# A change to a kernel

A Trainium2 kernel in raw Bass. Each change is traced through the code before it is run; then its result is given, and at the end why.

## The inputs

From the reference program:

~~~python
D_MODEL = 1024
BATCH = 1
SEQ = 256
DEPTH = 2
MIX_WIDTH = D_MODEL
GROUP_WIDTH = MIX_WIDTH // 4
HEAD_DIM = 64
H_A = GROUP_WIDTH // HEAD_DIM
H_IDX = 4
D_IDX = 64
TOPK_MAX = 256
H_B = GROUP_WIDTH // HEAD_DIM
MLA_Q_RANK = 256
MLA_KV_RANK = 128
MLA_NOPE = 64
MLA_ROPE = 32
MLA_V = 64
ROPE_THETA = 10000.0
H_C = GROUP_WIDTH // HEAD_DIM
S5_GROUP_CH = 16
S5_GROUPS = GROUP_WIDTH // S5_GROUP_CH
S5_STATE = 64
REL_BUCKETS = 32
REL_MAX_DIST = 128
PEER_HEADS = 8
PEER_KEYS = 128
PEER_N = PEER_KEYS * PEER_KEYS
PEER_DKEY = 256
PEER_TOPK = 16
PEER_CHUNK = 128
Q_BLOCK = 128
EPS = 1e-6
IN_SIZES = (H_A * HEAD_DIM, H_A * HEAD_DIM, H_A * HEAD_DIM,
            H_IDX * D_IDX, D_IDX, H_IDX,
            MLA_Q_RANK, MLA_KV_RANK, MLA_ROPE,
            H_C * HEAD_DIM, H_C * HEAD_DIM, H_C * HEAD_DIM, H_C,
            GROUP_WIDTH)
IN_WIDTH = sum(IN_SIZES)
kernel_name = "hybrid_dsa_mla_fox_s5_peer_block"
~~~

The reference program's inputs, by name, type and shape:

~~~text
x: float32 [1, 256, 1024]
c: float32 [1, 1024]
positions: int32 [1, 256]
rel_bias: float32 [32, 4]
ada_w: float32 [2, 1024, 6144]
ada_b: float32 [2, 6144]
norm1_g: float32 [2, 1024]
w_in: float32 [2, 1024, 2536]
mla_q_norm_g: float32 [2, 256]
mla_kv_norm_g: float32 [2, 128]
mla_w_uq: float32 [2, 256, 384]
mla_w_ukv: float32 [2, 128, 512]
fox_b_f: float32 [2, 4]
s5_A_re: float32 [2, 16, 64]
s5_A_im: float32 [2, 16, 64]
s5_log_dt: float32 [2, 16]
s5_B_re: float32 [2, 16, 64, 16]
s5_B_im: float32 [2, 16, 64, 16]
s5_C_re: float32 [2, 16, 16, 64]
s5_C_im: float32 [2, 16, 16, 64]
s5_D: float32 [2, 256]
s5_w_glu: float32 [2, 256, 256]
s5_b_glu: float32 [2, 256]
group_norm_g: float32 [2, 1024]
w_out: float32 [2, 1024, 1024]
norm2_g: float32 [2, 1024]
peer_w_q: float32 [2, 1024, 2048]
peer_subkeys1: float32 [2, 128, 128]
peer_subkeys2: float32 [2, 128, 128]
peer_u: float32 [2, 16384, 1024]
peer_v: float32 [2, 16384, 1024]
final_g: float32 [1024]
~~~

## The kernel

This version passes the check below. Parts that the changes do not touch are left out, as marked.

~~~python
from contextlib import ExitStack
import numpy as np
import concourse.bass as bass
from concourse import mybir
F32 = mybir.dt.float32
F32R = mybir.dt.float32r
I32 = mybir.dt.int32
U32 = mybir.dt.uint32
ALU = mybir.AluOpType
ACT = mybir.ActivationFunctionType
AX_X = mybir.AxisListType.X
P = 128
DEPTH = 2
D = 1024
KT = D // P
T = 256
TT = T // P
GW = 256
HEADS = 4
HD = 64
KV_RANK = 128
NOPE = 64
ROPE = 32
EPS = 1e-6
TOPK = 64
BUCKETS = 32
MAX_DIST = 128
# ... lines 28 to 31 left out
KEYS = 128
BIG = 1.0e30
TAKEN = -3.0e38
BLOCK = KT * P
RING = 4
SPLIT = 4
# ... lines 38 to 40 left out
PERM = [0, 2, 1, 3]
MIX_BLOCKS = ["du0", "du1", "B0", "iq0", "iq1", "ik", "aq0", "aq1", "ak0", "ak1", "B1", "av0", "av1",
              "cq0", "cq1", "ckv", "kr", "fq0", "fq1", "fk0", "fk1", "fv0", "fv1", "UQ", "UKV"]
ADA = 6 * KT
PQ = 2 * PH
MIX = len(MIX_BLOCKS) + KT
# ... lines 47 to 53 stand in the diff
POOL_LOWS = PQ + FIRST_LATE + SPLIT
DVE_LOWS = EARLY - POOL_LOWS
QUADS = T // 4
LATE = KEYS - SPLIT
# ... lines 58 to 76 left out
def columns(sizes):
    at, out = 0, {}
# ... lines 79 to 82 left out
CONST_AT, N_CONST = columns([("ident", P), ("ones", P), ("iota", P),
                             ("freq", 3), ("phase", 3), ("mul", 3), ("thr", BUCKETS - 1), ("neghalf", TT)])
MIXC_AT, N_MIXC = columns([("utri", TT * T), ("causal", P + T), ("time", T)])
SMALL_AT, N_SMALL = columns([("n1g", KT), ("n2g", KT), ("adab", ADA), ("qg", 2), ("kvg", 1), ("gng", KT), ("lre", NS5),
                             ("lim", NS5), ("ldt", NS5), ("D", 2), ("bglu", 2), ("iwcf", KT * 8), ("bf", HEADS),
                             ("sk1", P), ("sk2", P)])
VEC_AT, N_VEC = columns([("c", KT), ("fg", KT), ("rel", BUCKETS * HEADS)])
INV2PI = float(np.float32(1 / (2 * np.pi)))
TWOPI = 6.283185
PI = 3.1415925
MAGIC = 12582912.0
C1 = 6.28125
C2 = float(np.float32(np.round((2 * np.pi - C1) * 2 ** 20) / 2 ** 20))
C3 = float(np.float32(2 * np.pi - C1 - C2))
# ... lines 97 to 100 left out
        a, at = (k, CONST_AT) if name in CONST_AT else (km, MIXC_AT)
# ... lines 102 to 114 left out
    scale = (NOPE + ROPE) ** -0.5
# ... lines 116 to 120 left out
    thr = [b if b < exact else int(np.ceil(exact * (MAX_DIST / exact) ** ((b - exact) / (BUCKETS - exact)) - 1e-9))
           for b in range(1, BUCKETS)]
# ... lines 123 to 125 left out
def build(nc, stream, s5w, consts, mixc, small, vec, pos, x_in, out):
    with ExitStack() as ctx:
        def sb(name, shape, dt=F32):
            return ctx.enter_context(nc.sbuf_tensor(name, shape, dt))
        def sem(name):
            return ctx.enter_context(nc.semaphore(name))
        base = (nc.sbuf_base + 31) // 32 * 32
        ctx.enter_context(nc.sbuf_tensor("slab", [P, 20480], F32))
        def at_byte(name, at, shape, dt=F32):
            return nc.alloc_sbuf_tensor_at(name, [P] + shape, dt, offset=base + at, align_bytes=32)
        KB = 1024
        ring = at_byte("ring", 0, [RING, BLOCK])
        split_hi = at_byte("split_hi", 16 * KB, [SPLIT, BLOCK], F32R)
        split_lo = at_byte("split_lo", 32 * KB, [SPLIT, BLOCK], F32R)
        tables = at_byte("tables", 16 * KB, [HEADS * (P + T) + 3 * T])
        KM = at_byte("KM", 26 * KB, [N_MIXC])
        s5raw = at_byte("s5raw", 32 * KB, [1024])
# ... lines 143 to 150 left out
        ada_ring = at_byte("ada_ring", 56 * KB, [2, BLOCK])
        pick = at_byte("pick", 64 * KB, [3, T])
        res = at_byte("res", 67 * KB, [TT, 3, P])
        ada_acc = at_byte("ada_acc", 64 * KB, [BLOCK])
# ... lines 155 to 157 left out
        t5 = tables[:, 0:HEADS * (P + T)].rearrange("p (q s) -> p q s", q=HEADS)
        rope = tables[:, HEADS * (P + T):].rearrange("p (r t) -> p r t", r=3)
        xT = sb("xT", [P, KT, T])
        grid = sb("grid", [P, KEYS * T])
        K = sb("K", [P, N_CONST])
        S = sb("S", [P, DEPTH, N_SMALL])
        V = sb("V", [P, N_VEC])
        mod2 = sb("mod2", [P, DEPTH, ADA])
        tiny = sb("tiny", [P, 216])
        g3 = grid[:, :].rearrange("p (a t) -> p a t", a=KEYS)
        def g(at, *shape):
            n = int(np.prod(shape))
            v = grid[:, at:at + n]
            if len(shape) == 2:
                v = v.rearrange("p (a b) -> p a b", a=shape[0])
            if len(shape) == 3:
                v = v.rearrange("p (a b c) -> p a b c", a=shape[0], b=shape[1])
            return v
# ... lines 176 to 189 left out
        sq = g(5696, KT, T)
        soft = g(5696, 2, HEADS, T)
        phase = g(8192, NS5 * T)
# ... lines 193 to 215 left out
        rstd = g(31488, T)
# ... lines 217 to 233 left out
        siluc = tn(KT)
        sc1 = tn(KT)
        sc2 = tn(KT)
        dt5, lr5, th5, mag5, phi5, phh5, phl5, ta5, tb5, tc5, cre5, cim5 = [tn(NS5) for _ in range(12)]
# ... lines 238 to 253 left out
        drel_hi = at_byte("drel_hi", 71 * KB, [(BUCKETS - 1) * HEADS], F32R)
        drel_lo = at_byte("drel_lo", 71 * KB + 512, [(BUCKETS - 1) * HEADS])
# ... lines 256 to 258 left out
        vc = at_byte("vc", 74 * KB, [TT, PH, PK])
        idxf = at_byte("idxf", 75 * KB, [PH, 2, PK])
        icf = at_byte("icf", 76 * KB, [2, PH, PK])
        icu = at_byte("icu", 77 * KB, [PH, PK], U32)
# ... lines 263 to 276 stand in the diff
                return KM[:, MIXC_AT[name][0]:MIXC_AT[name][1]]
            return K[:, CONST_AT[name][0]:CONST_AT[name][1]]
        def small_of(l, name):
            return S[:, l, SMALL_AT[name][0]:SMALL_AT[name][1]]
        ident, ones, iota = const("ident"), const("ones"), const("iota")
        utri = const("utri").rearrange("p (j t) -> p j t", j=TT)
        causal = const("causal")
        bank = ctx.enter_context(nc.psum_tensor("bank", [P, 8, 512], F32))
# ... lines 285 to 290 left out
        const_in, small_in, vec_in, pos_in, x_loaded = (sem(n) for n in ("const_in", "small_in", "vec_in", "pos_in", "x_loaded"))
        slot_filled = [sem(f"slot_filled{i}") for i in range(RING)]
        block_used = sem("block_used")
        s5w_in = sem("s5w_in")
# ... lines 295 to 297 left out
        rope_arg, rope_sin, rope_ready = sem("rope_arg"), sem("rope_sin"), sem("rope_ready")
        s5_exp, s5_lr, s5_mag, trig_arg, trig_ready, trig_arg2 = (sem(n) for n in ("s5_exp", "s5_lr", "s5_mag", "trig_arg", "trig_ready", "trig_arg2"))
# ... lines 300 to 305 left out
        logits_ready, logits_taken, max_ready, probs_ready = (sem(n) for n in ("logits_ready", "logits_taken", "max_ready", "probs_ready"))
        pt_ready, pt_taken, pv_done, pv_taken = sem("pt_ready"), sem("pt_taken"), sem("pv_done"), sem("pv_taken")
        yss_ready, yrs_ready, yn_ready = sem("yss_ready"), sem("yrs_ready"), sem("yn_ready")
        kr_ready = sem("kr_ready")
        gate_max, gate_exp, picked, pick_ready = sem("gate_max"), sem("gate_exp"), sem("picked"), sem("pick_ready")
        a_ready, gelu_done = sem("a_ready"), sem("gelu_done")
        hot_ready, g_ready, w_ready, late_done = sem("hot_ready"), sem("g_ready"), sem("w_ready"), sem("late_done")
        hot_step, column_ready = sem("hot_step"), sem("column_ready")
# ... lines 314 to 320 stand in the diff
        ada_filled = [sem(f"ada_filled{i}") for i in range(2)]
        hi_ready, lo_ready, late_lo, h_split = sem("hi_ready"), sem("lo_ready"), sem("late_lo"), sem("h_split")
# ... lines 323 to 346 stand in the diff
                    for j in range(RING):
                        sp.wait_ge(used, i * RING + (base + j + 1))
# ... lines 349 to 358 stand in the diff
                if l + 1 == DEPTH:
# ... lines 360 to 381 stand in the diff
                    gp.tensor_tensor(yrs[:, n % 2:n % 2 + 1], yss[:, n % 2:n % 2 + 1], const("neghalf")[:, 0:1],
                                     ALU.pow).then_inc(yrs_ready, 1)
                e0 = early_at(l)
                def low(i, j):
                    pool.wait_ge(hi_ready, i * SPLIT + (l * EARLY + j + 1))
                    gp.tensor_tensor(split_lo[:, j, :], ring[:, (e0 + j) % RING, :], split_hi[:, j, :].bitcast(F32), ALU.subtract)\
                        .then_inc(lo_ready, 1)
# ... lines 389 to 391 left out
        def out_rows(act, l, n, take):
# ... lines 393 to 397 left out
            for k in range(2):
                last = nc.scalar.activation(ynT[:, kt0 + k, i * P:i * P + P], t[:, k * P:k * P + P], ACT.Copy,
                                            scale=small_of(l, "gng")[:, kt0 + k:kt0 + k + 1])
            last.then_inc(act_taken, 1)
        @block.scalar
        def _(act):
            steps = [0]
            def link(ins):
                steps[0] += 1
                ins.then_inc(act_step, 1)
                act.wait_ge(act_step, steps[0])
# ... lines 409 to 415 left out
            def root(l, name, n, dst):
                nc.scalar.activation(dst, take(l, name), ACT.Sqrt, bias=epst[:, 0:1], scale=1.0 / n).then_inc(act_taken, 1)
            def squares(ready, l):
                for m in range(KT):
                    if ready is x_done:
                        act.wait_ge(x_done, l * KT + m + 1)
                    nc.scalar.activation(sq[:, m, :], xT[:, m, :], ACT.Square).then_inc(sq_ready, 1)
            act.wait_ge(vec_in, 16)
            act.wait_ge(zero_ready, 1)
# ... lines 425 to 466 stand in the diff
                    copy(l, f"iq{i}", iq[:, i, :])
                act.wait_ge(trig_arg, l + 1)
                nc.scalar.activation(sinT, phase, ACT.Sin, scale=TWOPI).then_inc(trig_ready, 1)
                act.wait_ge(trig_arg2, l + 1)
                nc.scalar.activation(cosT, tmp, ACT.Sin, scale=-TWOPI).then_inc(trig_ready, 1)
                copy(l, "ik", ik)
                act.wait_ge(s5_lr, l + 1)
                nc.scalar.activation(mag5, lr5, ACT.Exp).then_inc(s5_mag, 1)
# ... lines 475 to 601 left out
                for p in range(LATE_PAIRS):
# ... lines 603 to 615 left out
                    if n < T:
                        ins = nc.scalar.activation(g3[:, a0:a0 + 2, n:T], both[:, :, n:T], ACT.Gelu_apprx_tanh)
                    ins.then_inc(gelu_done, 1)
                act.wait_ge(w_done, l + 1)
                late = e0 + EARLY
# ... lines 621 to 637 left out
        def _(dve):
            v = nc.vector
            steps = [0]
            def link(ins):
                steps[0] += 1
                ins.then_inc(dve_step, 1)
                dve.wait_ge(dve_step, steps[0])
# ... lines 645 to 657 left out
            link(v.tensor_tensor(drel[:, :], V[:, r0 + HEADS:r0 + BUCKETS * HEADS], V[:, r0:r0 + (BUCKETS - 1) * HEADS], ALU.subtract))
            v.tensor_scalar(dist[:, 0:P], posf[:, 0:P], posc[:, 0:1], -1.0, ALU.subtract, ALU.mult)
            v.tensor_scalar(dist[:, P:P + T], posf, posc[:, 1:2], -1.0, ALU.subtract, ALU.mult)
            link(v.tensor_copy(drel_hi[:, :], drel[:, :]))
# ... lines 662 to 722 stand in the diff
                link(v.tensor_scalar(phi5, th5, INV2PI, None, ALU.mult))
                link(v.tensor_scalar(ta5, phi5, 4097.0, None, ALU.mult))
# ... lines 725 to 727 left out
                ph3 = phase.rearrange("p (j t) -> p j t", j=NS5)
                tm3 = tmp.rearrange("p (j t) -> p j t", j=NS5)
# ... lines 730 to 736 stand in the diff
                link(v.tensor_scalar(tmp, phase, MAGIC, -MAGIC, ALU.add, ALU.add))
                v.tensor_tensor(phase, phase, tmp, ALU.subtract).then_inc(trig_arg, 1)
# ... lines 739 to 744 stand in the diff
                s3 = sinT.rearrange("p (j t) -> p j t", j=NS5)
                v.tensor_tensor(ta5, mag5, c3[:, :, 1], ALU.mult)
                link(v.tensor_tensor(tb5, mag5, s3[:, :, 1], ALU.mult))
                link(v.tensor_scalar(ta5, ta5, -1.0, None, ALU.add))
# ... lines 749 to 804 left out
                for i in range(TT):
                    w = (i + 1) * P
                    at = 0 if i == 0 else P
# ... lines 808 to 832 left out
                v.tensor_copy(kB[hi, :, :], krA[hi].unsqueeze(1).broadcast_to([64, HEADS, T])).then_inc(kr_ready, 1)
                dve.wait_ge(f_log, l + 1)
                v.tensor_tensor(logf, mnf, lf, ALU.subtract)
                link(v.tensor_tensor(azf, lf, mnf, ALU.subtract))
                for i in range(TT):
# ... lines 838 to 843 stand in the diff
                dve.wait_ge(act_taken, taken_count(l, "fcum")[1])
                for i in range(TT):
                    w = (i + 1) * P
                    at = 0 if i == 0 else P
# ... lines 848 to 854 left out
                    v.scalar_tensor_tensor(y5[:, i, :], du[:, i, :], sm("D")[:, i:i + 1], take(l, f"y5_{i}"), ALU.mult, ALU.add)\
# ... lines 856 to 864 left out
                def maxima(n):
                    grp, i = n // 2, n % 2
                    w = (i + 1) * P
                    at = 0 if i == 0 else P
# ... lines 869 to 881 left out
                def outputs(n):
# ... lines 883 to 890 left out
                    v.tensor_tensor(y3, bank[:, 6 + i, 0:GW].rearrange("p (h d) -> p h d", h=HEADS),
                                    rs[:, 4 * i:4 * i + 4].unsqueeze(2).broadcast_to([P, HEADS, HD]), ALU.mult)\
                        .then_inc(pv_taken, 1)
                    dve.wait_ge(pv_taken, u + 1)
# ... lines 895 to 897 left out
                    v.tensor_scalar(yrow[:, i, :], yrow[:, i, :], yrs[:, i:i + 1], None, ALU.mult).then_inc(yn_ready, 1)
                for n in range(6):
# ... lines 900 to 906 stand in the diff
                dve.wait_ge(dve_taken, taken_count(l, f"out{KT - 1}")[1])
                normed(l, "ss2")
                for k in range(KT):
                    dve.wait_ge(h_ready, 2 * KT * l + KT + k + 1)
                    link(v.tensor_copy(h_hi[:, k, :], sq[:, k, :]))
                    v.tensor_tensor(h_lo[:, k, :], sq[:, k, :], h_hi[:, k, :].bitcast(F32), ALU.subtract).then_inc(h_split, 1)
# ... lines 913 to 958 left out
                def row_hots(q):
                    for t in range(4):
                        at = 4 * q + t
                        last = v.tensor_scalar(hotA[q % 2][:, t, :], iota, pick[:, 0, at:at + 1], pick[:, 2, at:at + 1], ALU.is_equal, ALU.mult)
                    last.then_inc(hot_ready, 1)
                def weigh(q):
                    done = FIRST_LATE + 2 * (q // 2)
                    at = slice(4 * q, 4 * q + 4)
# ... lines 967 to 994 left out
                late = early_at(l) + EARLY
                for j in range(SPLIT):
                    dve.wait_ge(vhi_ready, l * KEYS + j + 1)
                    v.tensor_tensor(w_lo[:, j, :], grid[:, j * T:j * T + T], w_hi[:, j, :].bitcast(F32), ALU.subtract).then_inc(v_ready, 1)
                def low(i, n, j):
                    s = j % SPLIT
                    dve.wait_ge(vhi_ready, i * n + (l * KEYS + SPLIT + j + 1))
# ... lines 1002 to 1026 stand in the diff
                            low(i, SPLIT, j)
                dve.wait_ge(v_used, (l + 1) * KEYS)
                for c in range(2):
                    v.tensor_copy(y_rows[:, 0, c * 512:c * 512 + 512], bank[:, 4 + c, :]).then_inc(y_copied, 1)
                for m in range(KT):
                    dve.wait_ge(y_turned, l * KT + m + 1)
                    v.scalar_tensor_tensor(xT[:, m, :], bank[:, m, 0:T],
                                           mod2[:, l, 5 * KT + m:5 * KT + m + 1], xT[:, m, :], ALU.mult, ALU.add).then_inc(x_done, 1)
# ... lines 1035 to 1042 left out
        def _(pe):
            mm = nc.tensor.matmul
            n_block = [0]
            to_free = [0]
            def free_block(first):
# ... lines 1048 to 1054 stand in the diff
                pe.wait_ge(slot_filled[n % RING], 16 * (n // RING + 1))
                return ring[:, n % RING, :].rearrange("p (k c) -> p k c", k=KT)
# ... lines 1057 to 1068 left out
            def sums_of(l, name, src, n, squares=None):
                r = free_region(l, name)
                for k in range(n):
                    if squares is not None:
                        pe.wait_ge(sq_ready, squares + k + 1)
                    last = mm(r, ones, src[:, k, :], start=(k == 0), stop=(k == n - 1))
# ... lines 1075 to 1109 stand in the diff
                    r = free_region(l, name)
                    for k in range(KT):
                        last = mm(r, b[:, k, :], hT[:, k, :], start=(k == 0), stop=(k == KT - 1))
# ... lines 1113 to 1272 left out
                def turn(n):
                    u = 6 * l + n
                    pe.wait_ge(yn_ready, u + 1)
                    r = free_region(l, f"yt{n}")
                    for k in range(2):
                        last = nc.tensor.transpose(r[:, k * P:k * P + P], yrow[:, n % 2, k * P:k * P + P], ident)
                    last.then_inc(region_filled, 1)
                for n in range(7):
                    if n < 6:
                        logits(n)
                    if n:
# ... lines 1284 to 1289 stand in the diff
                    b = load()
                    r = free_region(l, f"out{m}")
                    for k in range(KT):
                        last = mm(r, b[:, k, :], ynT[:, k, :], start=(k == 0), stop=(k == KT - 1))
# ... lines 1294 to 1373 left out
                def output_rows(i, n, a0):
                    for j in range(n):
                        s = (a0 + j) % SPLIT
                        pe.wait_ge(v_ready, i * n + (l * KEYS + a0 + j + 1))
                        for r in range(TT):
                            for half_w, half_v in ((w_hi, split_hi), (w_hi, split_lo), (w_lo, split_hi)):
                                for c in range(2):
                                    last = mm(bank[:, 4 + 2 * r + c, :], half_w[:, s, r * P:r * P + P],
# ... lines 1382 to 1392 stand in the diff
                pe.wait_ge(y_copied, 2 * TT * (l + 1))
                for m in range(KT):
                    for r in range(TT):
                        last = nc.tensor.transpose(bank[:, m, r * P:r * P + P],
# ... lines 1397 to 1478 left out
    for part, w in enumerate((i["s5_C_re"][l], i["s5_C_im"][l])):
# ... lines 1480 to 1489 left out
    stream = np.empty((N_BLOCKS, P, BLOCK), np.float32)
    for l in range(DEPTH):
        at = N_MAIN + (l - 1) * ADA if l else 0
        stream[at:at + ADA] = i["ada_w"][l].reshape(KT, P, ADA // KT, BLOCK).transpose(2, 0, 1, 3).reshape(ADA, P, BLOCK)
        at = ADA + l * LAYER_BLOCKS
        layer_blocks(i, l, stream[at:at + LAYER_BLOCKS])
    s5w = np.stack([s5_columns(i, l) for l in range(DEPTH)])
    small = np.stack([small_columns(i, l) for l in range(DEPTH)], axis=1)
# ... lines 1498 to 1500 left out
    pos = np.concatenate([np.broadcast_to(p[None, :], (P, T)), p.reshape(TT, P).T], axis=1)
    x = i["x"].reshape(T, KT, P).transpose(2, 1, 0)
    consts, mixc = constants()
# ... lines 1504 to 1512 left out
~~~

## The check

Each version is built for the chip and then run in the instruction-level simulator with its race detector on. The run must end, and the outputs must be finite and agree with the reference within bounds. A version can fail by a data race, a semaphore race, a deadlock, NaN or inf, wrong values, a read of memory that it has not written, or a refusal by the build. The simulator fills memory that was never written with NaN and refuses most reads of bytes that still belong to an earlier tile.

## Change 1, to the kernel above

~~~diff
--- before.py
+++ after.py
@@ -47,7 +47,14 @@
 LAYER_BLOCKS = MIX + PQ + 2 * KEYS
 N_MAIN = ADA + DEPTH * LAYER_BLOCKS
 N_BLOCKS = N_MAIN + (DEPTH - 1) * ADA
-ADA_TURNS = (0, 2, 4, 6, 9, 11, 13, 15)
+ADA_TURNS = (0, 2, 4, 6, 8, 10, 12, 13)
+FIRST_ADA = 2 * KT
+MIX_ADA = 3 * KT
+SKIP = ADA - FIRST_ADA
+TURN = 16
+LATE_ADA = ADA // KT + 1
+PRE_STEPS = 12
+MIX_SLOTS = 3
 EARLY = PQ + KEYS + SPLIT
 LATE_PAIRS = T // 8
 FIRST_LATE = KEYS - 2 * LATE_PAIRS
@@ -263,14 +270,16 @@
         icu2 = at_byte("icu2", 77 * KB + 512, [PH, PK], U32)
         gsum = tn(PH)
         posi = grid[:, 4096:4096 + T + TT].bitcast(I32)
-        posf = g(0, T)
-        ang = g(512, 3, T)
-        kk = g(1536, 3, T)
-        kw = g(2560, 3, T)
+        posf = g(29824, T)
+        ang = tables[:, 0:3 * T].rearrange("p (r t) -> p r t", r=3)
+        kk = tables[:, 3 * T:6 * T].rearrange("p (r t) -> p r t", r=3)
+        kw = rope
         dist = g(29440, P + T)
-        FIRST = BUCKETS - 1 - 4 * (ADA // KT)
-        ge = at_byte("ge", 32 * KB, [FIRST, P + T], F32R)
-        diag = at_byte("diag", 48 * KB, [2, HEADS, 2, P], F32R)
+        ge = at_byte("ge", 88 * KB + 4 * 16384, [BUCKETS - 1, P + T], F32R)
+        diagA = at_byte("diagA", 56 * KB, [2, HEADS, 2, P], F32R)
+        diagP = at_byte("diagP", 72 * KB, [2, HEADS, 2, P], F32R)
+        mix_ring = at_byte("mix_ring", 36 * KB, [MIX_SLOTS, BLOCK])
+        mix_acc = [at_byte(f"mix_acc{c}", at * KB, [BLOCK]) for c, at in enumerate((64, 72, 76))]
         ACC0 = 8192
         def const(name):
             if name in MIXC_AT:
@@ -314,7 +323,9 @@
         x_done, y_copied, y_turned = sem("x_done"), sem("y_copied"), sem("y_turned")
         out_ready, out_stored = sem("out_ready"), sem("out_stored")
         dve_step, act_step, zero_ready = sem("dve_step"), sem("act_step"), sem("zero_ready")
-        dist_ready, ge_ready, diag_ready, bucket_added, t5_ready = (sem(n) for n in ("dist_ready", "ge_ready", "diag_ready", "bucket_added", "t5_ready"))
+        dist_ready, ge_ready, bucket_added, t5_ready = (sem(n) for n in ("dist_ready", "ge_ready", "bucket_added", "t5_ready"))
+        act_diag, pool_diag = sem("act_diag"), sem("pool_diag")
+        mix_filled = [sem(f"mix_filled{i}") for i in range(MIX_SLOTS)]
         hotA, hotB = [[hots[:, j, part, :, :] for j in range(2)] for part in range(2)]
         spilled, mixc_in, tables_in = (sem(n) for n in ("spilled", "mixc_in", "tables_in"))
         ada_used, ada_columns = (sem(n) for n in ("ada_used", "ada_columns"))
@@ -323,24 +334,34 @@
         vhi_ready, v_ready, v_used = sem("vhi_ready"), sem("v_ready"), sem("v_used")
         turned_picks, w_done = sem("turned_picks"), sem("w_done")
         spill = nc.dram_tensor("spill", (P, HEADS * (P + T) + 3 * T), F32).ap()
+        def by_act(b):
+            return b % 3 == 0
+        POOL_BUCKETS = [b for b in range(BUCKETS - 1) if not by_act(b)]
+        ACT_BUCKETS = [b for b in range(BUCKETS - 1) if by_act(b)]
         block = ctx.enter_context(nc.Block())
         def mix_at(l):
-            return ADA + l * LAYER_BLOCKS
+            return FIRST_ADA + l * LAYER_BLOCKS
         def early_at(l):
             return mix_at(l) + MIX
         @block.sync
         def _(sp):
             sp.dma_start(V[:, :], vec).then_inc(vec_in, 16)
+            sp.dma_start(posi, pos).then_inc(pos_in, 16)
+            sp.dma_start(K[:, :], consts).then_inc(const_in, 16)
             for s in range(RING):
                 sp.dma_start(ring[:, s, :], stream[s]).then_inc(slot_filled[s], 16)
-                if s == 1:
-                    sp.dma_start(K[:, :], consts).then_inc(const_in, 16)
-                    sp.dma_start(posi, pos).then_inc(pos_in, 16)
-                    sp.dma_start(S[:, :, :], small).then_inc(small_in, 16)
+            sp.dma_start(xT[:, :, :], x_in).then_inc(x_loaded, 16)
+            sp.dma_start(S[:, :, :], small).then_inc(small_in, 16)
             sp.dma_start(KM[:, :], mixc).then_inc(mixc_in, 16)
-            sp.dma_start(xT[:, :, :], x_in).then_inc(x_loaded, 16)
             def fetch(n, s):
-                return sp.dma_start(ring[:, s, :], stream[bass.ds(n, 1)].rearrange("o p c -> (o p) c")).then_inc(slot_filled[s], 16)
+                return sp.dma_start(ring[:, s, :], stream[bass.ds(n + SKIP, 1)].rearrange("o p c -> (o p) c")).then_inc(slot_filled[s], 16)
+            def fetch_first(n):
+                at = n if n < FIRST_ADA else n + SKIP
+                sp.dma_start(ring[:, n % RING, :], stream[at]).then_inc(slot_filled[n % RING], 16)
+            def fetch_mod(k):
+                if k >= MIX_SLOTS:
+                    sp.wait_ge(ada_used, FIRST_ADA + k - MIX_SLOTS + 1)
+                sp.dma_start(mix_ring[:, k % MIX_SLOTS, :], stream[FIRST_ADA + k]).then_inc(mix_filled[k % MIX_SLOTS], 16)
             def segment(first, count, used, base):
                 turns = count // RING
                 with sp.Fori(0, turns, 1) as i:
@@ -349,10 +370,21 @@
                         fetch(i * RING + (first + j), (first + j) % RING)
                 for j in range(turns * RING, count):
                     sp.wait_ge(used, base + j + 1)
-                    sp.dma_start(ring[:, (first + j) % RING, :], stream[first + j]).then_inc(slot_filled[(first + j) % RING], 16)
-            segment(RING, ADA, ada_used, 0)
+                    sp.dma_start(ring[:, (first + j) % RING, :], stream[first + j + SKIP]).then_inc(slot_filled[(first + j) % RING], 16)
+            for j in range(FIRST_ADA):
+                sp.wait_ge(ada_used, j + 1)
+                fetch_first(RING + j)
+            for k in range(MIX_SLOTS):
+                fetch_mod(k)
+            mods_at = {2: (3, 4), 3: (5, 6, 7), 4: (8, 9, 10, 11), 7: (12, 13, 14), 20: range(15, MIX_ADA)}
+            for j in range(MIX):
+                sp.wait_ge(block_used, j + 1)
+                fetch_first(FIRST_ADA + RING + j)
+                for k in mods_at.get(j, ()):
+                    fetch_mod(k)
             for l in range(DEPTH):
-                segment(mix_at(l) + RING, MIX, block_used, l * MIX)
+                if l:
+                    segment(mix_at(l) + RING, MIX, block_used, l * MIX)
                 segment(early_at(l) + RING, POOL_LOWS, lo_ready, l * POOL_LOWS)
                 segment(early_at(l) + RING + POOL_LOWS, DVE_LOWS, late_lo, l * DVE_LOWS)
                 late = early_at(l) + EARLY
@@ -360,22 +392,35 @@
                     segment(late + RING, LATE - RING, v_ready, l * KEYS + SPLIT)
                     break
                 sp.wait_ge(w_done, l + 1)
-                with sp.Fori(0, ADA // KT, 1) as i:
-                    for j in range(20):
-                        sp.wait_ge(v_ready, i * 20 + (l * KEYS + SPLIT + j + 1))
-                        fetch(i * 20 + (late + RING + j), (late + RING + j) % RING)
+                def turn(i, at, source, used):
+                    for j in range(TURN):
+                        sp.wait_ge(v_ready, i * TURN + (l * KEYS + SPLIT + at + j + 1))
+                        fetch(i * TURN + (late + RING + at + j), (late + RING + at + j) % RING)
                         if j in ADA_TURNS:
                             k = ADA_TURNS.index(j)
-                            sp.wait_ge(ada_used, i * 8 + (ADA + k - 1))
-                            sp.dma_start(ada_ring[:, k % 2, :], stream[bass.ds(i * 8 + (N_MAIN + l * ADA + k), 1)]
+                            sp.wait_ge(ada_used, i * KT + (used + k - 1))
+                            sp.dma_start(ada_ring[:, k % 2, :], stream[bass.ds(i * KT + (source + k), 1)]
                                          .rearrange("o p c -> (o p) c")).then_inc(ada_filled[k % 2], 16)
-                segment(late + RING + 120, LATE - 120, v_ready, l * KEYS + SPLIT + 120)
+                turn(0, 0, FIRST_ADA + MIX_ADA, FIRST_ADA + MIX_ADA)
+                with sp.Fori(0, ADA // KT, 1) as i:
+                    turn(i, TURN, N_MAIN + l * ADA, ADA)
+                segment(late + RING + LATE_ADA * TURN, LATE - LATE_ADA * TURN, v_ready, l * KEYS + SPLIT + LATE_ADA * TURN)
             sp.wait_ge(out_ready, 1)
             sp.dma_start(out, hT[:, :, :]).then_inc(out_stored, 16)
             sp.wait_ge(out_stored, 16)
         @block.gpsimd
         def _(pool):
             gp = nc.gpsimd
+            pool.wait_ge(const_in, 16)
+            pool.wait_ge(dist_ready, 1)
+            for n, b in enumerate(POOL_BUCKETS):
+                if n >= 2:
+                    pool.wait_ge(bucket_added, POOL_BUCKETS[n - 2] + 1)
+                for part, d in enumerate((drel_hi[:, :].bitcast(F32), drel_lo)):
+                    step = d[:, b * HEADS:b * HEADS + HEADS].rearrange("p (x y) -> p y x", x=2).unsqueeze(3).broadcast_to([P, 2, 2, P])
+                    last = gp.tensor_tensor(diagP[:, n % 2, :, part, :].rearrange("p (y x) c -> p y x c", y=2),
+                                            ident.unsqueeze(1).unsqueeze(1).broadcast_to([P, 2, 2, P]), step, ALU.mult)
+                last.then_inc(pool_diag, 1)
             for l in range(DEPTH):
                 for n in range(6):
                     pool.wait_ge(yss_ready, 6 * l + n + 1)
@@ -425,42 +470,47 @@
             nc.scalar.activation(siluc[:, :], V[:, VEC_AT["c"][0]:VEC_AT["c"][1]], ACT.Sigmoid).then_inc(silu_ready, 1)
             act.wait_ge(dist_ready, 1)
             act.wait_ge(const_in, 16)
-            def diagonals(b, j):
+            def diagonals(n):
+                b = ACT_BUCKETS[n]
+                if n >= 2:
+                    act.wait_ge(bucket_added, ACT_BUCKETS[n - 2] + 1)
                 for q in range(HEADS):
                     for part, d in enumerate((drel_hi[:, :].bitcast(F32), drel_lo)):
-                        last = nc.scalar.activation(diag[:, j, q, part, :], ident, ACT.Copy, scale=d[:, bass.ds(b * HEADS + PERM[q], 1)])
-                last.then_inc(diag_ready, 1)
-            for b in range(3):
-                if b == 2:
-                    act.wait_ge(bucket_added, 1)
-                diagonals(b, b % 2)
-            with act.Fori(0, (BUCKETS - 4) // 2, 1) as i:
-                for j in range(2):
-                    act.wait_ge(bucket_added, i * 2 + (2 + j))
-                    diagonals(i * 2 + (3 + j), (3 + j) % 2)
-            act.wait_ge(rope_arg, 1)
-            nc.scalar.activation(rope[:, :, :], kw, ACT.Sin).then_inc(rope_sin, 1)
-            act.wait_ge(bucket_added, BUCKETS - 1)
-            for q in range(HEADS):
-                at = VEC_AT["rel"][0] + PERM[q]
-                nc.scalar.activation(t5[:, q, :], bank[:, 2 + q, 0:P + T], ACT.Identity, bias=V[:, at:at + 1]).then_inc(t5_ready, 1)
+                        last = nc.scalar.activation(diagA[:, n % 2, q, part, :], ident, ACT.Copy,
+                                                    scale=d[:, b * HEADS + PERM[q]:b * HEADS + PERM[q] + 1])
+                last.then_inc(act_diag, 1)
+            for n in range(2):
+                diagonals(n)
+            act.wait_ge(x_loaded, 16)
+            squares(x_loaded, -1)
+            act.wait_ge(small_in, 16)
+            act.dma_start(s5raw[:, :], s5w[0]).then_inc(s5w_in, 16)
+            nc.scalar.activation(dt5, small_of(0, "ldt"), ACT.Exp).then_inc(s5_exp, 1)
+            for n in range(2, 5):
+                diagonals(n)
+            root(0, "ss1", D, rstd)
+            for n in range(5, len(ACT_BUCKETS)):
+                diagonals(n)
             for l in range(DEPTH):
-                act.wait_ge(small_in, 16)
                 if l:
                     act.wait_ge(v_used, l * KEYS)
-                act.dma_start(s5raw[:, :], s5w[l]).then_inc(s5w_in, 16)
-                if l:
+                    act.dma_start(s5raw[:, :], s5w[l]).then_inc(s5w_in, 16)
                     act.dma_start(KM[:, :], mixc).then_inc(mixc_in, 16)
                     act.dma_start(tables[:, :], spill).then_inc(tables_in, 16)
-                nc.scalar.activation(dt5, small_of(l, "ldt"), ACT.Exp).then_inc(s5_exp, 1)
-                if l == 0:
-                    act.wait_ge(x_loaded, 16)
-                squares(x_done if l else x_loaded, l - 1)
-                root(l, "ss1", D, rstd)
+                    nc.scalar.activation(dt5, small_of(l, "ldt"), ACT.Exp).then_inc(s5_exp, 1)
+                    squares(x_done, l - 1)
+                    root(l, "ss1", D, rstd)
                 for k in range(KT):
                     act.wait_ge(xr_ready, 2 * KT * l + k + 1)
                     nc.scalar.activation(hT[:, k, :], sq[:, k, :], ACT.Identity, bias=mod2[:, l, k:k + 1],
                                          scale=sc1[:, k:k + 1]).then_inc(h_ready, 1)
+                if l == 0:
+                    act.wait_ge(rope_arg, 1)
+                    nc.scalar.activation(rope[:, :, :], kw, ACT.Sin).then_inc(rope_sin, 1)
+                    act.wait_ge(bucket_added, BUCKETS - 1)
+                    for q in range(HEADS):
+                        at = VEC_AT["rel"][0] + PERM[q]
+                        nc.scalar.activation(t5[:, q, :], bank[:, 2 + q, 0:P + T], ACT.Identity, bias=V[:, at:at + 1]).then_inc(t5_ready, 1)
                 copy(l, "du0", du[:, 0, :])
                 copy(l, "du1", du[:, 1, :])
                 for i in range(2):
@@ -662,61 +712,58 @@
             v.tensor_tensor(drel_lo[:, :], drel[:, :], drel_hi[:, :].bitcast(F32), ALU.subtract).then_inc(dist_ready, 1)
             dve.wait_ge(dist_ready, 1)
             thr = CONST_AT["thr"][0]
-            def reached(b, slot):
-                v.tensor_scalar(ge[:, slot, :], dist, K[:, bass.ds(b + thr, 1)], None, ALU.is_ge).then_inc(ge_ready, 1)
-            for b in range(FIRST):
-                reached(b, b)
-            for i in range(3):
-                last = v.tensor_scalar(ang[:, i, :], posf, const("freq")[:, i:i + 1], None, ALU.mult)
-            link(last)
-            link(v.tensor_scalar(kk, ang, INV2PI, MAGIC, ALU.mult, ALU.add))
-            link(v.tensor_scalar(kk, kk, -MAGIC, None, ALU.add))
-            link(v.scalar_tensor_tensor(ang, kk, -C1, ang, ALU.mult, ALU.add))
-            link(v.scalar_tensor_tensor(ang, kk, -C2, ang, ALU.mult, ALU.add))
-            link(v.scalar_tensor_tensor(ang, kk, -C3, ang, ALU.mult, ALU.add))
-            for i in range(3):
-                last = v.tensor_scalar(kk[:, i, :], ang[:, i, :], const("phase")[:, i:i + 1], None, ALU.add)
-            link(last)
-            link(v.tensor_scalar(kw, kk, PI, -2 * PI, ALU.is_gt, ALU.mult))
-            link(v.tensor_tensor(kw, kw, kk, ALU.add))
-            v.tensor_scalar(kw, kw, PI, -PI, ALU.min, ALU.max).then_inc(rope_arg, 1)
-            def add_biases(l, b):
-                dve.wait_ge(ada_columns, ADA // KT * (l + 1))
-                link(v.tensor_tensor(mod2[:, l, :], bank[:, b, 0:ADA], small_of(l, "adab"), ALU.add))
+            def reached(b):
+                v.tensor_scalar(ge[:, b, :], dist, K[:, thr + b:thr + b + 1], None, ALU.is_ge).then_inc(ge_ready, 1)
+            def add_biases(l, first, count, columns):
+                link(v.tensor_tensor(mod2[:, l, first:first + count], columns, small_of(l, "adab")[:, first:first + count], ALU.add))
+            def fold(acc, b, k, used):
+                if k == 0:
+                    ins = v.tensor_scalar(acc, b, siluc[:, 0:1], None, ALU.mult)
+                else:
+                    dve.wait_ge(ada_used, used)
+                    ins = v.scalar_tensor_tensor(acc, b, siluc[:, k:k + 1], acc, ALU.mult, ALU.add)
+                ins.then_inc(ada_used, 1)
+            for b in range(4):
+                reached(b)
             dve.wait_ge(silu_ready, 2)
+            for n in range(FIRST_ADA):
+                dve.wait_ge(slot_filled[n % RING], 16 * (n // RING + 1))
+                fold(g(ACC0 + n // KT * BLOCK, BLOCK), ring[:, n % RING, :], n % KT, n)
+                for b in range(4 + 2 * n, min(6 + 2 * n, BUCKETS - 1)):
+                    reached(b)
+            def mix_step(n):
+                dve.wait_ge(mix_filled[n % MIX_SLOTS], 16 * (n // MIX_SLOTS + 1))
+                fold(mix_acc[n // KT][:, :], mix_ring[:, n % MIX_SLOTS, :], n % KT, FIRST_ADA + n)
+            def rope_arguments():
+                for i in range(3):
+                    last = v.tensor_scalar(ang[:, i, :], posf, const("freq")[:, i:i + 1], None, ALU.mult)
+                link(last)
+                link(v.tensor_scalar(kk, ang, INV2PI, MAGIC, ALU.mult, ALU.add))
+                link(v.tensor_scalar(kk, kk, -MAGIC, None, ALU.add))
+                link(v.scalar_tensor_tensor(ang, kk, -C1, ang, ALU.mult, ALU.add))
+                link(v.scalar_tensor_tensor(ang, kk, -C2, ang, ALU.mult, ALU.add))
+                link(v.scalar_tensor_tensor(ang, kk, -C3, ang, ALU.mult, ALU.add))
+                for i in range(3):
+                    last = v.tensor_scalar(kk[:, i, :], ang[:, i, :], const("phase")[:, i:i + 1], None, ALU.add)
+                link(last)
+                link(v.tensor_scalar(kw, kk, PI, -2 * PI, ALU.is_gt, ALU.mult))
+                link(v.tensor_tensor(kw, kw, kk, ALU.add))
+                v.tensor_scalar(kw, kw, PI, -PI, ALU.min, ALU.max).then_inc(rope_arg, 1)
             dve.wait_ge(small_in, 16)
-            with dve.Fori(0, ADA // KT, 1) as i:
-                for k in range(KT):
-                    dve.wait_ge(slot_filled[k % RING], i * (16 * KT // RING) + 16 * (k // RING + 1))
-                    acc = grid[:, bass.ds(i * BLOCK + ACC0, BLOCK)]
-                    if k == 0:
-                        ins = v.tensor_scalar(acc, ring[:, 0, :], siluc[:, 0:1], None, ALU.mult)
-                    else:
-                        ins = v.scalar_tensor_tensor(acc, ring[:, k % RING, :], siluc[:, k:k + 1], acc, ALU.mult, ALU.add)
-                    ins.then_inc(ada_used, 1)
-                    if k < 4:
-                        dve.wait_ge(bucket_added, i * 4 + (FIRST - 3 + k))
-                        reached(i * 4 + (FIRST + k), k)
-                    dve.wait_ge(ada_used, i * KT + (k + 1))
-            add_biases(0, 7)
-            dve.wait_ge(rope_sin, 1)
-            for i in range(3):
-                last = v.tensor_scalar(rope[:, i, :], rope[:, i, :], const("mul")[:, i:i + 1], None, ALU.mult)
-            last.then_inc(rope_ready, 1)
-            dve.wait_ge(rope_ready, 1)
-            dve.wait_ge(mixc_in, 16)
+            dve.wait_ge(ada_columns, FIRST_ADA // KT)
+            add_biases(0, 0, FIRST_ADA, bank[:, 7, 0:FIRST_ADA])
             for l in range(DEPTH):
                 sm = lambda n: small_of(l, n)
-                dve.wait_ge(small_in, 16)
-                v.scalar_tensor_tensor(sc1, mod2[:, l, KT:2 * KT], 1.0, sm("n1g"), ALU.add, ALU.mult)
-                link(v.scalar_tensor_tensor(sc2, mod2[:, l, 4 * KT:5 * KT], 1.0, sm("n2g"), ALU.add, ALU.mult))
+                link(v.scalar_tensor_tensor(sc1, mod2[:, l, KT:2 * KT], 1.0, sm("n1g"), ALU.add, ALU.mult))
                 def normed(l, which):
                     dve.wait_ge(act_taken, taken_count(l, which)[1])
                     link(v.reciprocal(rstd, rstd))
                     for k in range(KT):
                         v.tensor_tensor(sq[:, k, :], xT[:, k, :], rstd, ALU.mult).then_inc(xr_ready, 1)
-                if l:
-                    dve.wait_ge(mixc_in, 16 * (l + 1))
+                if l == 0:
+                    normed(l, "ss1")
+                    rope_arguments()
+                dve.wait_ge(mixc_in, 16 * (l + 1))
                 dve.wait_ge(s5_exp, l + 1)
                 v.tensor_tensor(lr5, sm("lre"), dt5, ALU.mult).then_inc(s5_lr, 1)
                 link(v.tensor_tensor(th5, sm("lim"), dt5, ALU.mult))
@@ -730,7 +777,8 @@
                 time = const("time").unsqueeze(1).broadcast_to([P, NS5, T])
                 link(v.tensor_tensor(ph3, time, phh5.unsqueeze(2).broadcast_to([P, NS5, T]), ALU.mult))
                 link(v.tensor_scalar(tmp, phase, MAGIC, -MAGIC, ALU.add, ALU.add))
-                normed(l, "ss1")
+                if l:
+                    normed(l, "ss1")
                 link(v.tensor_tensor(phase, phase, tmp, ALU.subtract))
                 link(v.tensor_tensor(tm3, time, phl5.unsqueeze(2).broadcast_to([P, NS5, T]), ALU.mult))
                 link(v.tensor_tensor(phase, phase, tmp, ALU.add))
@@ -739,6 +787,15 @@
                 dve.wait_ge(trig_arg, l + 1)
                 link(v.tensor_scalar(tmp, phase, 0.25, None, ALU.add))
                 v.scalar_tensor_tensor(tmp, tmp, 0.5, tmp, ALU.is_gt, ALU.subtract).then_inc(trig_arg2, 1)
+                if l == 0:
+                    dve.wait_ge(bucket_added, BUCKETS - 1)
+                    for n in range(PRE_STEPS):
+                        mix_step(n)
+                    dve.wait_ge(rope_sin, 1)
+                    for i in range(3):
+                        last = v.tensor_scalar(rope[:, i, :], rope[:, i, :], const("mul")[:, i:i + 1], None, ALU.mult)
+                    last.then_inc(rope_ready, 1)
+                    dve.wait_ge(rope_ready, 1)
                 dve.wait_ge(trig_ready, 2 * (l + 1))
                 dve.wait_ge(s5_mag, l + 1)
                 c3 = cosT.rearrange("p (j t) -> p j t", j=NS5)
@@ -838,6 +895,9 @@
                     last = v.tensor_copy(nlogf[:, i, :, :], azf[:, i * HEADS:i * HEADS + HEADS].unsqueeze(2)
                                          .broadcast_to([P, HEADS, P]))
                 last.then_inc(logf_ready, 1)
+                if l == 0:
+                    for n in range(PRE_STEPS, PRE_STEPS + 4):
+                        mix_step(n)
                 for h in range(HEADS):
                     v.tensor_tensor(qB[:, h, :], take(l, f"qB{h}"), rope[:, 0, :], ALU.mult).then_inc(dve_taken, 1)
                 dve.wait_ge(cb_ready, l + 1)
@@ -900,7 +960,14 @@
                     maxima(n)
                     if n:
                         outputs(n - 1)
+                    if l == 0 and n < 4:
+                        for m in (2 * n, 2 * n + 1):
+                            mix_step(PRE_STEPS + 4 + m)
                 outputs(5)
+                if l == 0:
+                    dve.wait_ge(ada_columns, (FIRST_ADA + MIX_ADA) // KT)
+                    add_biases(0, FIRST_ADA, MIX_ADA, bank[:, 6, T:T + MIX_ADA])
+                v.scalar_tensor_tensor(sc2, mod2[:, l, 4 * KT:5 * KT], 1.0, sm("n2g"), ALU.add, ALU.mult)
                 for m in range(KT):
                     v.scalar_tensor_tensor(xT[:, m, :], take(l, f"out{m}"), mod2[:, l, 2 * KT + m:2 * KT + m + 1], xT[:, m, :],
                                            ALU.mult, ALU.add).then_inc(dve_taken, 1)
@@ -1002,25 +1069,24 @@
                     v.tensor_tensor(split_lo[:, s, :], ring[:, (late + j) % RING, :], split_hi[:, s, :].bitcast(F32), ALU.subtract)
                     v.tensor_tensor(w_lo[:, s, :], grid[:, bass.ds(i * (n * T) + (SPLIT + j) * T, T)],
                                     w_hi[:, s, :].bitcast(F32), ALU.subtract).then_inc(v_ready, 1)
-                def ada_step(i, k):
-                    dve.wait_ge(ada_filled[k % 2], i * (16 * KT // 2) + 16 * (k // 2 + 1))
-                    b = ada_ring[:, k % 2, :]
-                    if k == 0:
-                        dve.wait_ge(ada_columns, i + (l + 1) * (ADA // KT))
-                        ins = v.tensor_scalar(ada_acc[:, :], b, siluc[:, 0:1], None, ALU.mult)
-                    else:
-                        dve.wait_ge(ada_used, i * KT + ((l + 1) * ADA + k))
-                        ins = v.scalar_tensor_tensor(ada_acc[:, :], b, siluc[:, k:k + 1], ada_acc[:, :], ALU.mult, ALU.add)
-                    ins.then_inc(ada_used, 1)
+                def turn(i, at, chunk):
+                    for j in range(TURN):
+                        low(i, TURN, at + j)
+                        if j - 2 in ADA_TURNS:
+                            k = ADA_TURNS.index(j - 2)
+                            dve.wait_ge(ada_filled[k % 2], i * (16 * KT // 2) + 16 * (chunk * KT // 2 + k // 2 + 1))
+                            if k == 0:
+                                dve.wait_ge(ada_columns, i + ((FIRST_ADA + MIX_ADA) // KT + chunk))
+                            fold(ada_acc[:, :], ada_ring[:, k % 2, :], k, i * KT + (FIRST_ADA + MIX_ADA + chunk * KT + k))
                 if l + 1 < DEPTH:
+                    turn(0, 0, 0)
                     with dve.Fori(0, ADA // KT, 1) as i:
-                        for j in range(20):
-                            low(i, 20, j)
-                            if j - 2 in ADA_TURNS:
-                                ada_step(i, ADA_TURNS.index(j - 2))
-                    for j in range(120, LATE):
+                        turn(i, TURN, 1)
+                    for j in range(LATE_ADA * TURN, LATE):
                         low(0, 0, j)
-                    add_biases(l + 1, 0)
+                    dve.wait_ge(ada_columns, (FIRST_ADA + MIX_ADA) // KT + LATE_ADA)
+                    add_biases(l, 5 * KT, KT, bank[:, 0, 0:KT])
+                    add_biases(l + 1, 0, ADA, bank[:, 0, KT:KT + ADA])
                 else:
                     with dve.Fori(0, LATE // SPLIT, 1) as i:
                         for j in range(SPLIT):
@@ -1048,7 +1114,7 @@
                 if to_free[0]:
                     first.then_inc(block_used, to_free[0])
                     to_free[0] = 0
-            n_block[0] = ADA
+            n_block[0] = FIRST_ADA
             def load():
                 n = n_block[0]
                 n_block[0] += 1
@@ -1075,35 +1141,42 @@
                     if k == 0 and n > 1:
                         free_block(last)
                 last.then_inc(region_filled, 1)
-            def ada_sums(b, i, acc):
+            def ada_sums(b, i, acc, first=0):
                 for m in range(KT):
-                    last = mm(bank[:, b, bass.ds(i * KT + m, 1)], acc[:, m * P:m * P + P], ones[:, 0:1], start=True, stop=True)
+                    last = mm(bank[:, b, bass.ds(i * KT + (first + m), 1)], acc[:, m * P:m * P + P], ones[:, 0:1], start=True, stop=True)
                 last.then_inc(ada_columns, 1)
             pe.wait_ge(const_in, 16)
-            def add_bucket(b, slot, j):
+            def add_bucket(b):
                 pe.wait_ge(ge_ready, b + 1)
-                pe.wait_ge(diag_ready, b + 1)
+                if by_act(b):
+                    n = ACT_BUCKETS.index(b)
+                    pe.wait_ge(act_diag, n + 1)
+                    d = diagA[:, n % 2, :, :, :]
+                else:
+                    n = POOL_BUCKETS.index(b)
+                    pe.wait_ge(pool_diag, n + 1)
+                    d = diagP[:, n % 2, :, :, :]
                 for q in range(HEADS):
                     for part in range(2):
-                        last = mm(bank[:, 2 + q, 0:P + T], diag[:, j, q, part, :], ge[:, slot, :],
-                                  start=isinstance(b, int) and b + part == 0, stop=False, skip_group_check=True)
+                        last = mm(bank[:, 2 + q, 0:P + T], d[:, q, part, :], ge[:, b, :],
+                                  start=b + part == 0, stop=False, skip_group_check=True)
                 last.then_inc(bucket_added, 1)
-            for b in range(FIRST):
-                add_bucket(b, b, b % 2)
-            with pe.Fori(0, ADA // KT, 1) as i:
-                for k in range(4):
-                    add_bucket(i * 4 + (FIRST + k), k, (FIRST + k) % 2)
-            for i in range(ADA // KT):
-                pe.wait_ge(ada_used, i * KT + KT)
-                acc = g(ACC0 + i * BLOCK, BLOCK)
-                ada_sums(7, i, acc)
+            for b in range(BUCKETS - 1):
+                add_bucket(b)
+                if b == 8:
+                    sums_of(0, "ss1", sq, KT, 0)
+                if b in (14, 21):
+                    n = (14, 21).index(b)
+                    pe.wait_ge(ada_used, (n + 1) * KT)
+                    ada_sums(7, n, g(ACC0 + n * BLOCK, BLOCK))
             pe.wait_ge(zero_ready, 1)
             for l in range(DEPTH):
                 if l:
                     pe.wait_ge(x_done, l * KT)
                     n_block[0] = mix_at(l)
-                pe.wait_ge(const_in, 16)
-                sums_of(l, "ss1", sq, KT, 2 * KT * l)
+                    sums_of(l, "ss1", sq, KT, 2 * KT * l)
+                else:
+                    pe.wait_ge(t5_ready, HEADS)
                 pe.wait_ge(h_ready, 2 * KT * l + KT)
                 def transposed(name):
                     b = load()
@@ -1284,6 +1357,11 @@
                         weighted(n - 1)
                     if n >= 2:
                         turn(n - 2)
+                if l == 0:
+                    pe.wait_ge(pv_taken, 5)
+                    pe.wait_ge(ada_used, FIRST_ADA + MIX_ADA)
+                    for c in range(MIX_ADA // KT):
+                        ada_sums(6, c, mix_acc[c], T)
                 turn(5)
                 pe.wait_ge(act_taken, taken_count(l, "yt5")[1])
                 for m in range(KT):
@@ -1382,11 +1460,14 @@
                                               half_v[:, s, c * 512:c * 512 + 512], start=False, stop=False, skip_group_check=True)
                         last.then_inc(v_used, 1)
                 if l + 1 < DEPTH:
+                    def turn(i, at, chunk):
+                        output_rows(i, TURN, at)
+                        pe.wait_ge(ada_used, i * KT + (FIRST_ADA + MIX_ADA + (chunk + 1) * KT))
+                        ada_sums(0, i, ada_acc, chunk * KT)
+                    turn(0, 0, 0)
                     with pe.Fori(0, ADA // KT, 1) as i:
-                        output_rows(i, 20, 0)
-                        pe.wait_ge(ada_used, i * KT + ((l + 1) * ADA + KT))
-                        ada_sums(0, i, ada_acc)
-                    output_rows(0, 8, 120)
+                        turn(i, TURN, 1)
+                    output_rows(0, TURN, LATE_ADA * TURN)
                 else:
                     with pe.Fori(0, KEYS // SPLIT, 1) as i:
                         output_rows(i, SPLIT, 0)
~~~

### Trace

1. Diff in order.
- Constants: FIRST_ADA=16, MIX_ADA=24, SKIP=32, TURN=16, LATE_ADA=7, PRE_STEPS=12, MIX_SLOTS=3.
- Buffers: `posf`, `ang`, `kk`, `kw`, `ge` move; `diagA`, `diagP`, `mix_ring`, `mix_acc` are new.
- Semaphores: `act_diag`, `pool_diag`, `mix_filled` replace `diag_ready`.
- Sync: early DMAs reordered, `fetch_mod` added, late turns of 16.
- Pool: builds 20 bucket diagonals. Activation: builds 11; squares and root move up; rope and t5 move after h.
- Vector: folds unrolled, rope arguments later, mix steps spread, `sc2` later.
- PE: buckets unrolled, ss1 at b==8, sums into bank 7, bank 6 and bank 0.

2. Do the moved buffers collide? The slab is 80 KiB and `xT` is 8*256*4 = 8 KiB, so `grid` starts at 88 KiB. `ge` starts at grid element 16384 and holds 31*384 = 11904, ending at 28288. `dist` is 29440..29824, `posf` 29824..30080, `rstd` 31488..31744, `sq` 5696..7744. The accumulators are 8192..10240, and `phase` (NS5 = 8) covers the same elements. Vector writes `phase` only after `dve.wait_ge(ada_columns, FIRST_ADA // KT)`, so PE has read both accumulators. That closes.

3. Slab: `tables` 16..25 KiB, `KM` 26..30.5, `s5raw` 32..36, `mix_ring` 36..48, `diagA` 56..64, `mix_acc[0]` 64..68, `drel_hi` and `drel_lo` 71..72, `diagP` 72..80, `mix_acc[1]` and `[2]` 72..80. Can mix_step(8) overwrite a live `diagP`? It follows `dve.wait_ge(bucket_added, BUCKETS - 1)`, when all 31 buckets have been read. `ang` and `kk` lie under `t5`; t5 is written after `rope_arg`, raised by Vector's last rope operation. Some other slab and grid placements are left out.

4. Pool diagonals: does the head order match? "p (x y) -> p y x" gives h = 2x+y for q = 2y+x: q=0,1,2,3 give 0,2,1,3, which is PERM. Operands are SBUF only, and Pool already writes an F32R `split_lo`. Slot reuse at n=2 waits for `POOL_BUCKETS[0] + 1` = 2, meaning bucket 1 was added. For Activation n=2 waits 1, and n=4 waits 7. The matrix contents and reuse are right.

5. Can the bucket chain deadlock? `root(0, "ss1")` needs PE past b=8, so Activation diagonals n=0..2 (buckets 0, 3, 6) and Pool's 1, 2, 4, 5, 7, 8. Activation issues n up to 4 first, and n=4 needs bucket 6 added. PE at b=14 waits `ada_used` 8; Vector's folds wait on ring fills alone, and `ge` has 31 own slots. At b=21 it waits 16. The start flag is set only at b=0, part=0, once in each of banks 2 to 5; ada sums start only in bank 7. The PSUM page of the Trainium skill says a starting matmul clears bits over its own bank, so the bucket sums survive.

6. Main ring: the 16 waits `ada_used` j+1 fetch n=4..19; n=16 reads stream[48], the first mix block. `mix_at(0)` = 16 keeps slots aligned modulo 4. Layer 1 starts at 321, +32 = 353 = 48+305. Correct.

7. Mix ring: the k counts are 3+2+3+4+3+9 = 24. fetch_mod(3) waits 17, mix_step(0) done; fetch_mod(23) waits 37, mix_step(20) done. Slot 0 is never overwritten early, and the `mix_filled` target 16*(n//3+1) matches.

8. Does Sync block a block that Vector needs? Steps 0..11 need k up to 11, issued at j=4 with `block_used` 5, so iq1 freed. Vector later waits `s5_mag`, which Activation raises after `copy(l, "ik", ik)`; the passing order therefore already lets PE reach ik without Vector going further. Step 15 needs j=20, fk1 freed. Vector's next consumer is qB from UQ, later than fv0 in MIX_BLOCKS, so PE reaches it without Vector passing this point. UKV, fetched at the same j=20 before the mods, is index 24. The out blocks wait for mix_step(20), at attention n=2, before PE needs them. No cycle.

9. Bank 6: PE waits `pv_taken` 5, so outputs(4), the last reader of bank 6 columns 0..255, is finished. outputs(5) reads bank 7. PE also waits `ada_used` 40, reached at Vector's n=3. It writes columns 256..279 and raises `ada_columns` to 5; Vector waits for 5. Could a later out region overtake that read? The region map is left out, so no failure can be read from the lines.

10. mod2 coverage: columns 0..15 come first (sc1 and shift), 16..39 before `sc2` and the gate, 40..47 from bank 0 before the final xT update. `sc2` carries no link, but the out updates follow it and `normed(l, "ss2")` comes behind a wait on the last `dve_taken`; Activation reads it after `xr_ready`. In the Vector skill page a held start or DRAIN is no visibility fence, yet here completion is passed on by later increments of the same strict FIFO queue. Initialised and ordered on this reading.

11. Late turns: chunk 0 has source 40, used 40. Sync k=2 waits 41, fold 0 done. Chunk 1 k=0 waits 47, fold 6 of chunk 0 (slot 0) done. Vector's `ada_filled` target in chunk 1 starts at 16*(4+1). Fold k=7 sits at j=15, row 19; its split slot needs PE's row 15, which PE issues before waiting `ada_used` 48. `ada_columns` ends at 5+7 = 12, the awaited value. Rows: 7*16 = 112, then PE does 16 more and Vector 12 more (LATE = 124). Bank 0 holds columns 0..55; PE's transposes there wait on `y_copied`, raised after both add_biases.

12. t5 and regions: PE now waits `t5_ready` HEADS before mix work, so Activation's reads of banks 2 to 5 end first. Activation's order h, rope, t5 needs nothing from PE after bucket 30. `rope` is multiplied only after `rope_sin`.

13. The riskiest new access is the bank 6 sum with its Vector read; the write side is closed by `pe.wait_ge(pv_taken, 5)`, the read side by `ada_columns`, with only the unseen region map and unseen placements left open. The forecast is that the version passes.

Verdict before the run: it passes the check (chance of passing: 77 in 100).

### Result

The version passed the check. It also gave the right result on a Trainium2 chip.

## Why change 1 passed

A near version deadlocked:

~~~text
DeadlockException: Deadlock detected!
simulate(): machine quiescent with 39 timeline(s) still parked — deadlock:
  core 0 I-1239: parked on SemWait { wait: SyncWait { sync_type: semaphore, id: 112, ant_name: Some("region_filled"), wait_mode: sem_ge_imm, wait_value: Some(32), wait_reg: None }, receive_overhead_ns: 8 }
  core 0 I-206: parked on SemWait { wait: SyncWait { sync_type: semaphore, id: 109, ant_name: Some("block_used"), wait_mode: sem_ge_imm, wait_value: Some(24), wait_reg: None }, receive_overhead_ns: 0 }
[cut]
~~~

From that version to this one:

~~~diff
--- before.py
+++ after.py
@@ -377,5 +377,5 @@
             for k in range(MIX_SLOTS):
                 fetch_mod(k)
-            mods_at = {2: (3, 4), 3: (5, 6, 7), 4: (8, 9, 10, 11), 7: (12, 13, 14), len(MIX_BLOCKS) - 1: range(15, MIX_ADA)}
+            mods_at = {2: (3, 4), 3: (5, 6, 7), 4: (8, 9, 10, 11), 7: (12, 13, 14), 20: range(15, MIX_ADA)}
             for j in range(MIX):
                 sp.wait_ge(block_used, j + 1)
~~~

The weakest place is Sync's order in layer 0, where one queue feeds both the mix blocks and `mix_ring`. Vector runs `mix_step(15)` before its loop of `take(l, f"qB{h}")`, and that step needs `fetch_mod(15)`.

The key `20: range(15, MIX_ADA)` issues it after `sp.wait_ge(block_used, 21)`, when fk1 (index 20) is freed. That block precedes UQ (index 23), so it needs no qB take. `fetch_first` at j=20 also requests UKV before Sync waits for `mix_step(12)` at `ada_used` 29.

The near version keys the same fetches to `len(MIX_BLOCKS) - 1`, which is 24. Sync must then see `block_used` reach 24 at j=23, so UQ must be freed, and 25 before the fetch. The message shows a wait for `block_used` 24. Vector would be held in `mix_step(15)`, so the qB regions are not taken. PE likely cannot finish UQ for want of a free region; `free_region` is left out. The message names no engine; the `region_filled` 32 wait is likely a reader of PE's regions.

The deciding rule comes from the code: a fetch that Vector needs must not stand behind a block whose release needs Vector to go on past that fetch. The chip gave the right result for this version; no chip run of the near version is shown.

The trace in hindsight. The forecast was right. Step 8 decided it: it placed step 15 behind fk1 and put qB's block UQ later, the same order the near version breaks.

Step 5 is false in "Vector's folds wait on ring fills alone": `fold` also has `dve.wait_ge(ada_used, used)` for every k except 0. Only Vector increments that semaphore, so no cycle follows. Its conclusion that the bucket sums survive also leaves out `sums_of(0, "ss1", sq, KT, 0)`, which starts a group between buckets 8 and 9 in a region whose bank is not printed; the pass settles that point, the trace did not.

Step 10 rested on an inference: "completion is passed on by later increments of the same strict FIFO queue" is drawn from skill pages that call VectorE's queue strict FIFO. The same step is false in "a held start or DRAIN is no visibility fence": the Vector page says this of the DRAIN only, and says that a held instruction starts only when every earlier Vector instruction has finished. Steps 3 and 9 left placements and the region map open. The pass settles that the simulator finds no race or wrong value there; the chip's right result covers that run's values, not every schedule.

To carry over. When one DMA queue serves two rings, check that each fetch a consumer needs is not queued behind a slot release that itself depends on that consumer advancing past that fetch. Recount the block index at which the fetch is keyed.
